# A change to a kernel

A Trainium2 kernel in raw Bass. Each change is traced through the code before it is run; then its result is given, and at the end why.

## The inputs

From the reference program:

~~~python
D_MODEL = 1024
BATCH = 1
SEQ = 256
DEPTH = 1
ATTN_GROUPS = ((128, 1), (512, 4), (2048, 16))
N_ATTN_GROUPS = len(ATTN_GROUPS)
ATTN_HEADS = 8
ATTN_HEAD_DIM = D_MODEL // 16
ATTN_GROUP_WIDTH = ATTN_HEADS * ATTN_HEAD_DIM
ATTN_QKV_WIDTH = N_ATTN_GROUPS * ATTN_GROUP_WIDTH
RET_HEADS = 4
RET_KEY_DIM = D_MODEL // 8
RET_VALUE_DIM = 2 * RET_KEY_DIM
RET_QK_WIDTH = RET_HEADS * RET_KEY_DIM
RET_V_WIDTH = RET_HEADS * RET_VALUE_DIM
RET_CHUNK = 128
N_BRANCHES = 2
IN_SPLITS = (ATTN_QKV_WIDTH, ATTN_QKV_WIDTH, ATTN_QKV_WIDTH,
             RET_QK_WIDTH, RET_QK_WIDTH, RET_V_WIDTH, RET_V_WIDTH,
             D_MODEL, D_MODEL)
IN_WIDTH = sum(IN_SPLITS)
N_EXPERT_GROUPS = 4
EXPERTS_PER_GROUP = 8
N_EXPERTS = N_EXPERT_GROUPS * EXPERTS_PER_GROUP
TOP_K_IN_GROUP = 2
EXPERT_FF = D_MODEL // 2
EPS = 1e-6
kernel_name = "hybrid_dilated_attn_retention_hmoe_block"
_drawn_inputs = setup_inputs
def setup_inputs(seed: int = 0) -> dict:
    key = jax.random.key(seed)
    ks = jax.random.split(key, 16)
    f32 = jnp.float32
    nrm = lambda k, shape, fan_in: jax.random.normal(k, shape, f32) * (fan_in ** -0.5)
    gain = lambda k, shape: 1.0 + 0.01 * jax.random.normal(k, shape, f32)
    return {
        "x": jax.random.normal(ks[0], (BATCH, SEQ, D_MODEL), f32),
        "g_mix": gain(ks[1], (DEPTH, D_MODEL)),
        "w_in": nrm(ks[2], (DEPTH, D_MODEL, IN_WIDTH), D_MODEL),
        "w_attn_branch": nrm(ks[3], (DEPTH, ATTN_GROUP_WIDTH, D_MODEL), ATTN_GROUP_WIDTH),
        "w_ret_branch": nrm(ks[4], (DEPTH, RET_V_WIDTH, D_MODEL), RET_V_WIDTH),
        "w_out": nrm(ks[5], (DEPTH, D_MODEL, D_MODEL), D_MODEL),
        "g_ffn": gain(ks[6], (DEPTH, D_MODEL)),
        "w_group_router": nrm(ks[7], (DEPTH, D_MODEL, N_EXPERT_GROUPS), D_MODEL),
        "b_group_router": 0.01 * jax.random.normal(ks[8], (DEPTH, N_EXPERT_GROUPS), f32),
        "w_expert_router": nrm(ks[9], (DEPTH, D_MODEL, N_EXPERTS), D_MODEL),
        "b_expert_router": 0.01 * jax.random.normal(ks[10], (DEPTH, N_EXPERTS), f32),
        "w_gate": nrm(ks[11], (DEPTH, N_EXPERTS, D_MODEL, EXPERT_FF), D_MODEL),
        "w_up": nrm(ks[12], (DEPTH, N_EXPERTS, D_MODEL, EXPERT_FF), D_MODEL),
        "w_down": nrm(ks[13], (DEPTH, N_EXPERTS, EXPERT_FF, D_MODEL), EXPERT_FF),
        "g_final": gain(ks[14], (D_MODEL,)),
    }
def setup_inputs(seed=0):
    import zlib
    import numpy as np
    out = dict(_drawn_inputs(seed))
    spreads = {}
    factors = {'b_group_router': 3.907, 'b_expert_router': 8.0, 'g_final': 33.124, 'g_ffn': 3.133}
    for name, (base, spread) in spreads.items():
        noise = np.random.default_rng([zlib.crc32(name.encode()), seed]).standard_normal(out[name].shape)
        drawn = base * np.exp(spread * noise) if base else spread * noise
        out[name] = __import__('jax').numpy.asarray(drawn.astype(out[name].dtype))
    for name, factor in factors.items():
        out[name] = (out[name] * factor).astype(out[name].dtype)
    return out
~~~

## The kernel

This version passes the check below. Parts that the changes do not touch are left out, as marked.

~~~python
from contextlib import ExitStack
import numpy as np
import concourse.bass as bass
from concourse import mybir
ALU = mybir.AluOpType
ACT = mybir.ActivationFunctionType
AX_X = mybir.AxisListType.X
F32 = mybir.dt.float32
F32R = mybir.dt.float32r
I32 = mybir.dt.int32
U32 = mybir.dt.uint32
BF16 = mybir.dt.bfloat16
P = 128
GROUPS = ((128, 1), (512, 4), (2048, 16))
HEADS = 8
HEAD_DIM = 64
# ... lines 17 to 20 left out
SLOTS = 32
TEAM = 4
# ... lines 23 to 30 left out
def hybrid_block(nc, x, g_mix, w_in, w_attn, w_ret, w_out, g_ffn, w_router, b_router,
                 w_gate, w_up, w_down, g_final, out):
    T, D = x.shape
    TT = T // P
    KT = D // P
    NG = len(GROUPS)
    AW = HEADS * HEAD_DIM
    RK = D // 8
    RV = 2 * RK
    E, _, FF = w_gate.shape
    FT = FF // P
    NP = E // TEAM
    PAIRS = HEADS // 2
    NR = N_GROUPS + E
    ROUNDS = T // SLOTS
# ... lines 46 to 51 stand in the diff
    COL_RQ = 3 * NG * AW
    COL_RK = COL_RQ + RET_HEADS * RK
    COL_RV = COL_RK + RET_HEADS * RK
    COL_RG = COL_RV + RET_HEADS * RV
    COL_GA = COL_RG + RET_HEADS * RV
    COL_GR = COL_GA + D
# ... lines 58 to 63 left out
    wd_v = w_down.rearrange("e (p c) d -> e p (c d)", p=P)
    attn_v = [w_in_v[:, :, c:c + NG * AW].rearrange("p k (g n) -> p k g n", g=NG) for c in (COL_Q, COL_K, COL_V)]
    qk_v = w_in_v[:, :, COL_RQ:COL_RV].rearrange("p k (h n) -> p k h n", h=2)
    gates_v = w_in_v[:, :, COL_GA:COL_GA + 2 * D].rearrange("p k (h n) -> p k h n", h=2)
    x_v = x.rearrange("(a p) d -> p a d", p=P)
    out_v = out.rearrange("(a p) d -> p a d", p=P)
    with ExitStack() as ctx:
        def sb(name, shape, dt=F32):
            return ctx.enter_context(nc.sbuf_tensor(name, shape, dt))
        def sem(name):
            return ctx.enter_context(nc.semaphore(name))
        ps = ctx.enter_context(nc.psum_tensor("ps", [P, 8, 512], F32))
        RAW = 1024
        ring_at = -(-nc.sbuf_base // 32) * 32
        ring = sb("ring", [P, 6, 4096])
# ... lines 79 to 83 left out
        xs = store[:, 0:TT * D].rearrange("p (a d) -> p a d", a=TT)
        oAT = nc.alloc_sbuf_tensor_at("oAT", [P, 2, PAIRS, T], F32R, offset=store_at + 4 * TT * D)
# ... lines 86 to 91 left out
        gain = sb("gain", [P, D])
        one_row = sb("one_row", [1, P])
        ident = sb("ident", [P, P])
        before = sb("before", [P, P], BF16)
# ... lines 96 to 105 left out
        d3_home = nc.alloc_sbuf_tensor_at("d3_home", [P, 2 * D], F32, offset=d3_at)
        AT_CROSS_ODD, AT_SAME, AT_FAR, AT_CROSS_EVEN = 0, 1, 2, 4
        table = bias_t[:, 0:(AT_CROSS_EVEN + 1) * P].rearrange("p (b q) -> p b q", q=P)
        BLOCKS = (((0, 0), (1, 0), (2, 0), (0, 1)), ((0, 0), (0, 1), (1, 1), (2, 1)))
# ... lines 110 to 112 left out
        slot_ids = sb("slot_ids", [P, ROUNDS * SLOTS])
        rev_ids = sb("rev_ids", [P, NR])
        ss = sb("ss", [P, 4, TT])
        ms = sb("ms", [P, 4, TT])
        rstd = sb("rstd", [P, 3, TT])
# ... lines 118 to 125 left out
        def carve(at):
            def take(n):
                at[0] += n
                return work[:, at[0] - n:at[0]]
# ... lines 130 to 134 left out
        junk = take(D)
# ... lines 136 to 150 left out
        x2 = take(TT * D).rearrange("p (a d) -> p a d", a=TT)
# ... lines 152 to 155 left out
        hid = take(FF)
        onehot = take(TT * P).rearrange("p (a s) -> p a s", a=TT)
        gated = take(TT * P).rearrange("p (a s) -> p a s", a=TT)
        d3_tail = take(2 * D)
        take = carve([0])
# ... lines 161 to 166 stand in the diff
        oRT_at = -(-nc.sbuf_base // 32) * 32
        oRT = sb("oRT", [P, 2, 2 * RET_HEADS, T], F32R)
        oRT_slot = nc.alloc_sbuf_tensor_at("oRT_slot", [P, 4096], F32, offset=oRT_at)
        spare = sb("spare", [P, 4096])
        stats = sb("stats", [P, 2 * TT, 6])
# ... lines 172 to 197 left out
        gatedT = sb("gatedT", [P, T])
        logitsT = gatedT[:, 0:P]
        started = nc.alloc_sbuf_tensor_at("started", [1, PASSES, NP], F32, offset=wr_at)[:, :, :]
        order_f = gatedT[0:1, 0:PASSES]
        begin_f = gatedT[0:1, PASSES:2 * PASSES]
        res = hn[:, :, :, :].rearrange("p a k q -> p a (k q)")
        s_x = [sem(f"s_x{t}") for t in range(TT)]
        s_gain, gain_psum, gain_ready = sem("s_gain"), sem("gain_psum"), sem("gain_ready")
# ... lines 206 to 223 left out
        stream_half, sq_half, ms_half = sem("stream_half"), sem("sq_half"), sem("ms_half")
# ... lines 225 to 227 left out
        sq_done = sem("sq_done")
        ms_done = sem("ms_done")
        rstd_done = sem("rstd_done")
# ... lines 231 to 262 left out
        xg_ev = sem("xg_ev")
        gate_part = sem("gate_part")
        gate_done, up_done, silu_done, hid_ready = sem("gate_done"), sem("up_done"), sem("silu_done"), sem("hid_ready")
        hidT_done, hidT_ev = sem("hidT_done"), sem("hidT_ev")
        pgt_done, pgt_ev = sem("pgt_done"), sem("pgt_ev")
# ... lines 268 to 275 stand in the diff
        Q_GATE = Q_RET + 3 * TWOS
        Q_ATTN = Q_GATE + GI
        Q_WRET = Q_ATTN + PAIRS // CH
        Q_OUT = Q_WRET + 2 * RET_HEADS // CH
        QUADS = Q_OUT + KT // CH
        W_A, W_R, W_G, W_B = 2 * NG * P, 4 * RV, 2 * 512, D
        def raw(s, n):
            return ring[:, 0, s * RAW:s * RAW + n]
# ... lines 284 to 288 left out
        slots = [ring[:, s, :] for s in range(6)] + [oRT_slot[:, :], mid[:, :], store[:, :], hT_slot[:, :],
                                                         spare[:, :]]
        MERGED = ((0, 1), (1, 2), (2, 4), (4, 6), (6, 8))
        G_AT, U_AT, D_AT = (3, 4, 5, 10), (7, 0, 1, 2), (8, 9, 6)
        def final_pass(eng):
            return eng.value_load(last_pass[0:1, 0:1], min_val=NP - 1, max_val=PASSES - 1)
        def bank(b, n=512):
            return ps[:, b, 0:n]
        def banks(b, n=1024):
            return ps[:, b:b + 2, :].rearrange("p b n -> p (b n)")[:, 0:n]
        def s_cols(u):
            return bank(u, UW)
        def by_parity(ap):
            return ap.rearrange("p (q a) -> p a q", a=TT)
        TURN_BANKS = 5
        def turned(k):
            at = k // TURN_BANKS * T
            return ps[:, NG + k % TURN_BANKS, at:at + T]
        block = ctx.enter_context(nc.Block())
        @block.sync
        def _(sp):
# ... lines 310 to 352 left out
            sp.dma_start(gain[:, :], wd_v[3][:, 3 * D:4 * D]).then_inc(early, 16)
            def first_home(at, end):
                sp.dma_start(d3_home[:, at:end], wd_v[3][:, at:end]).then_inc(early, 16)
# ... lines 356 to 366 left out
            def load_whole(p, view, at, js, loaded):
                for j in js:
                    sp.dma_start(slots[at[j]], expert(view, p, j)).then_inc(loaded, 16)
# ... lines 370 to 385 left out
            def load_tail(p, n, loaded):
                sp.dma_start(d3_tail[:, 0:n], expert(wd_v, p, 3)[:, 2 * D:2 * D + n]).then_inc(loaded, 16)
            def load_ups(p, done):
                sp.wait_ge(up_done, done)
                load_whole(p, wu_v, U_AT, range(TEAM), up_loaded)
            def load_downs(p, done, n_tail):
                sp.wait_ge(down_done[1], done)
                load_whole(p, wd_v, D_AT, (0, 1, 2), down_loaded)
                sp.dma_start(d3_home[:, :], expert(wd_v, p, 3)[:, 0:2 * D]).then_inc(down_loaded, 16)
# ... lines 395 to 397 left out
            for s in range(CH):
                sp.wait_ge(chunk_used, CH * (Q_OUT + 1) + s + 1)
                words = slice(s * RAW, (s + 1) * RAW)
# ... lines 401 to 405 left out
            load_tail(0, D, down_loaded)
            sp.wait_ge(first_ready, 1)
            q = sp.value_load(first_team[0:1, 0:1], min_val=0, max_val=1)
            sp.dma_start(d3_tail[:, D:2 * D], expert(wd_v, q, 3)[:, 3 * D:4 * D]).then_inc(tail_loaded, 16)
            for k, end, done, count in ((0, 2, gate_part, 1), (2, 4, gate_part, 2), (4, KT, gate_done, 1)):
                sp.wait_ge(done, count)
                for j in range(TEAM):
                    words = slice(k * FF, end * FF)
                    sp.dma_start(slots[G_AT[j]][:, words], expert(wg_v, q, j)[:, words]).then_inc(gate_loaded, 16)
            load_ups(q, 1)
            load_downs(q, 1, D)
# ... lines 417 to 420 left out
            n_last = final_pass(sp)
            with sp.Fori(1, n_last - 1) as n:
                p = team_of(n + 1)
                sp.wait_ge(gate_done, n + 1)
                load_whole(p, wg_v, G_AT, range(TEAM), gate_loaded)
                load_ups(p, n + 1)
                load_downs(p, n + 1, 2 * D)
            q = NP - 1
            sp.wait_ge(gate_done, n_last)
            load_whole(q, wg_v, G_AT, range(TEAM), gate_loaded)
            sp.wait_ge(up_done, n_last)
            load_whole(q, wu_v, U_AT, range(TEAM), up_loaded)
            sp.wait_ge(down_done[1], n_last)
            def last_piece(j, at, n_words, loaded):
                if j < 3:
                    to = slots[D_AT[j]][:, at:at + n_words]
                else:
                    to = d3_home[:, at:at + n_words] if at < 2 * D else d3_tail[:, at - 2 * D:at - 2 * D + n_words]
                sp.dma_start(to, expert(wd_v, q, j)[:, at:at + n_words]).then_inc(loaded, 16)
            for j in range(TEAM):
                last_piece(j, 0, 2 * D, last_down[1])
            for j in range(TEAM):
                last_piece(j, 2 * D, D, last_down[2])
            for h in range(2):
                for j in range(TEAM):
# ... lines 446 to 452 stand in the diff
        @block.gpsimd
        def _(pool):
            link, _n = chain(pool, pool_chain, 0)
            link(pool.memset(ident[:, :], 0.0))
            pool.affine_select(out=ident[:, :], in_=ident[:, :], compare_op=ALU.not_equal, fill=1.0, base=0,
# ... lines 458 to 460 left out
            def inv_root(n):
                for t in range(TT):
                    pool.wait_ge(ms_done, TT * n + t + 1)
                    pool.tensor_tensor(out=rstd[:, n, t:t + 1], in0=ms[:, n, t:t + 1], in1=half_neg[:, 0:1],
                                       op=ALU.pow).then_inc(rstd_done, 1)
# ... lines 466 to 476 left out
            pool.iota(slot_ids[:, :], pattern=[[1, ROUNDS * SLOTS]], base=1, channel_multiplier=0,
# ... lines 478 to 488 left out
            for at, n, ahead in ((AT_CROSS_ODD, 2, -1), (AT_CROSS_EVEN, 1, 1)):
                near = table[:, at:at + n, :]
# ... lines 491 to 507 left out
        def _(act):
            act.dma_start(mix_k[:, :], g_mix.rearrange("(p k) -> p k", k=KT)).then_inc(s_mix, 16)
            def high(Q, s, n):
# ... lines 511 to 514 left out
                act.activation(high_of, raw(s, n), ACT.Copy).then_inc(hi_ready, 1)
            for t in range(TT):
                act.wait_ge(s_x[t], 16)
                if t > 0:
                    act.wait_ge(sq_done, t)
                act.activation(junk, xs[:, t, :], ACT.Square, accum_out=ss[:, 0, t:t + 1]).then_inc(sq_done, 1)
            high(0, 0, W_A)
            act.wait_ge(s_mix, 16)
            for m in range(CH):
                for k in (2 * m, 2 * m + 1):
# ... lines 525 to 527 left out
                    act.activation(hT[:, 0, k, :], turned(k), ACT.Copy, scale=mix_k[:, k:k + 1]).then_inc(hT_act, 1)
                if m < CH - 1:
                    high(0, m + 1, W_A)
            def attention(i, n_next):
# ... lines 532 to 534 left out
                act.activation(qT, ps[:, 0:NG, 0:T].rearrange("p g (q a) -> p g a q", a=TT), ACT.Copy,
                               scale=float(HEAD_DIM) ** -0.5).then_inc(aq_first, 1)
                for s in range(CH - 1):
                    high(3 * i + 2, s, W_A)
                for g in range(NG):
# ... lines 540 to 543 left out
                    act.activation(kT[:, g, :, :], by_parity(bank(NG + g, T)), ACT.Copy).then_inc(ak_first, 1)
                high(3 * i + 2, CH - 1, W_A)
                for u in range(4):
                    act.wait_ge(as_ready, 4 * i + u + 1)
                    act.activation(probs[u], probs[u], ACT.Exp, bias=negmax[:, u:u + 1],
                                   accum_out=den[:, u:u + 1]).then_inc(ap_ready, 1)
                for u in range(2):
                    act.wait_ge(apt_done, 4 * i + u + 1)
                    act.activation(probsT[u], s_cols(u), ACT.Copy).then_inc(apt_act, 1)
# ... lines 553 to 557 left out
                at = slice(i, i + 1) if isinstance(i, int) else bass.ds(i, 1)
                act.activation(oAT[:, 0, at, :].rearrange("p c (q a) -> p c a q", a=TT),
                               bank(4, T).rearrange("p (c a q) -> p c a q", c=1, a=TT), ACT.Copy).then_inc(aoT_hi, 1)
# ... lines 561 to 563 left out
            def turned_high(i):
                act.wait_ge(roT_done, i + 1)
                act.activation(oRT[:, 0, 4 * i:4 * i + 4, :].rearrange("p a t -> p (a t)"), banks(4),
                               ACT.Copy).then_inc(roT_hi, 1)
            act.wait_ge(age_done, 1)
            for h in range(RET_HEADS):
                act.activation(decay[:, h, :], age[:, :], ACT.Exp,
                               scale=float(np.log1p(-2.0 ** (-5.0 - h)))).then_inc(decay_done, 1)
            for i in range(TWOS):
# ... lines 573 to 575 left out
                act.activation(qkR.rearrange("p a t -> p (a t)"), banks(0), ACT.Copy).then_inc(rqk_ev, 1)
# ... lines 577 to 587 left out
                act.activation(vR.rearrange("p a t -> p (a t)"), banks(2), ACT.Copy).then_inc(rv_ev, 1)
# ... lines 589 to 593 left out
            for q in range(GI):
# ... lines 595 to 597 left out
                for a, dst in ((0, gateA), (1, gateR)):
                    act.activation(dst[:, 2 * q:2 * q + 2, :].rearrange("p c t -> p (c t)"), bank(2 * (q % 2) + a),
# ... lines 600 to 605 left out
            for u, (a, e) in enumerate(MERGED):
                high(Q_OUT + u // CH, u % CH, W_B)
                act.wait_ge(b_sum, u + 1)
                act.activation(merged_hi[:, a:e, :], merged[:, a:e, :], ACT.Copy).then_inc(b_hi, 1)
            for s in range(1, CH):
                high(Q_OUT + 1, s, W_B)
            def square_rows(t):
                act.wait_ge(sq_done, TT + t)
                act.wait_ge(x2_ev, 2 * t + 2)
                act.activation(hn[:, t, :, :].rearrange("p k q -> p (k q)"), x2[:, t, :], ACT.Square,
                               accum_out=ss[:, 1, t:t + 1]).then_inc(sq_done, 1)
            square_rows(0)
            for h in range(2):
                act.wait_ge(hT_psum, TURN_BANKS + 2 * h + 2)
                act.activation(h2T[:, 4 * h:4 * h + 4, P:2 * P], ps[:, 2 + h, :].rearrange("p (k t) -> p k t", k=4),
                               ACT.Copy).then_inc(hT_act, 1)
            square_rows(1)
            for t in range(TT):
                act.wait_ge(rstd_done, TT + t + 1)
                act.activation(hn[:, t, :, :], x2[:, t, :].rearrange("q (p k) -> q k p", k=KT), ACT.Copy,
                               scale=rstd[:, 1, t:t + 1]).then_inc(hn_done, 1)
            for t in range(TT):
                act.wait_ge(d_route, 1)
                act.activation(ra[:, t, 0:N_GROUPS], ra[:, t, 0:N_GROUPS], ACT.Exp,
# ... lines 630 to 641 stand in the diff
            act.dma_start(gain[0:1, :], g_final.unsqueeze(0)).then_inc(s_gain, 16)
            for h in range(2):
# ... lines 644 to 671 stand in the diff
            def low(Q, s, n):
                dve.wait_ge(hi_ready, CH * Q + s + 1)
                if is_in_place(Q):
                    dve.tensor_tensor(low_part[:, s, 0:n], raw(s, n), high_part[:, s, 0:n].bitcast(F32),
                                      ALU.subtract).then_inc(lo_ready, 1)
# ... lines 677 to 686 left out
            for g in range(1, NG):
                link(dve.tensor_single_scalar(resid_i, dist_i, GROUPS[g][1] - 1, ALU.bitwise_and))
                link(dve.tensor_copy(resid_f, resid_i))
                dve.scalar_tensor_tensor(table[:, AT_FAR + g - 1, :], resid_f, MASKED, dist, ALU.mult,
                                         ALU.add).then_inc(dil_done, 1)
                dve.wait_ge(dil_done, g)
            def mean_square(t):
                dve.wait_ge(sq_done, t + 1)
                dve.tensor_scalar(ms[:, 0, t:t + 1], ss[:, 0, t:t + 1], 1.0 / D, EPS, ALU.mult, ALU.add).then_inc(ms_done, 1)
            def norm_rows(t, cols):
                dve.wait_ge(rstd_done, t + 1)
                dve.tensor_scalar(normed[:, t, cols], xs[:, t, cols], rstd[:, 0, t:t + 1], None, ALU.mult).then_inc(normed_done, 1)
            mean_square(0)
            norm_rows(0, slice(0, HALF))
            mean_square(1)
            norm_rows(0, slice(HALF, D))
            norm_rows(1, slice(0, D))
            dve.wait_ge(s_mix, 16)
            for s in range(CH):
                low(0, s, W_A)
                for k in (2 * s, 2 * s + 1):
                    dve.wait_ge(hT_act, k + 1)
                    dve.scalar_tensor_tensor(hT[:, 1, k, :], turned(k), mix_k[:, k:k + 1], hT[:, 0, k, :].bitcast(F32), ALU.mult, ALU.subtract).then_inc(hT_dve, 1)
            def attention(i, n_next):
# ... lines 711 to 713 left out
                for g in range(NG):
                    dve.scalar_tensor_tensor(qT[:, g, :, :], by_parity(bank(g)[:, T:2 * T]), float(HEAD_DIM) ** -0.5,
                                             qT[:, g, :, :], ALU.mult, ALU.add).then_inc(aq_ev, 1)
                for s in range(CH):
                    if s == 2:
                        for g in range(NG):
                            dve.wait_ge(ak_first, NG * i + g + 1)
                            dve.tensor_tensor(kT[:, g, :, :], by_parity(bank(NG + g)[:, T:2 * T]), kT[:, g, :, :], ALU.add).then_inc(ak_ev, 1)
                    low(3 * i + 2, s, W_A)
                def normalise(u):
# ... lines 724 to 726 left out
                    dve.tensor_scalar(probs[u], probs[u], rden[:, u:u + 1], None, ALU.mult).then_inc(ap_norm, 1)
                dve.wait_ge(bias_done, NG)
                for u in range(4):
                    at = (1 - u // 2) * P
                    dve.wait_ge(as_done, 4 * i + u + 1)
                    dve.scalar_tensor_tensor(probs[u], bias_t[:, at:at + UW], slope[:, u % 2:u % 2 + 1], s_cols(u),
                                             ALU.mult, ALU.add).then_inc(as_chain, 1)
# ... lines 734 to 739 left out
                dve.tensor_scalar(slope[:, :], slope[:, :], 2.0 ** (-16.0 / HEADS), None, ALU.mult).then_inc(slope_chain, 1)
# ... lines 741 to 748 left out
                at = slice(i, i + 1) if isinstance(i, int) else bass.ds(i, 1)
# ... lines 750 to 763 left out
            for i in range(TWOS):
# ... lines 765 to 801 left out
                dve.tensor_tensor(oR, oR, swish, ALU.mult).then_inc(r_out, 1)
                low(Q_RET + 3 + 3 * i, 3, n_next)
            for q in range(GI):
                for s in range(CH):
                    low(Q_GATE + 1 + q, s, W_G if q < GI - 1 else W_B)
                if q == 0:
# ... lines 808 to 810 left out
                    dve.tensor_tensor(wr[:, :, :], wr[:, :, :], gain_k[:, :].unsqueeze(2).to_broadcast([P, KT, NR]),
                                      ALU.mult).then_inc(wr_ready, 1)
# ... lines 813 to 815 left out
            for b in range(KT // 2):
# ... lines 817 to 820 left out
                dve.tensor_tensor(merged[:, 2 * b:2 * b + 2, :], ps[:, 4 + b, :].rearrange("p (c t) -> p c t", c=2),
                                  gateA[:, 2 * b:2 * b + 2, :], ALU.mult).then_inc(bA_ev, 1)
# ... lines 823 to 825 left out
            def weigh_branch(u):
# ... lines 827 to 832 left out
                dve.tensor_tensor(gateR[:, tiles, :], ps[:, 0:KT // 2, :].rearrange("p b (c t) -> p (b c) t", c=2)[:, tiles, :],
                                  gateR[:, tiles, :], ALU.mult).then_inc(b_tmp, 1)
# ... lines 835 to 865 left out
            for t in range(TT):
                for h in range(2):
# ... lines 868 to 871 left out
                    cols = slice(h * HALF, (h + 1) * HALF)
                    dve.tensor_tensor(x2[:, t, cols], bank(4 + 2 * t + h), xs[:, t, cols], ALU.add).then_inc(x2_ev, 1)
# ... lines 874 to 877 left out
            for t in range(TT):
                dve.wait_ge(sq_done, TT + t + 1)
# ... lines 880 to 886 left out
            dve.wait_ge(rstd_done, 2 * TT)
# ... lines 888 to 919 left out
            dve.scalar_tensor_tensor(pos[:, :, :], pp, 1.0, sel[:, :, :], ALU.add, ALU.mult).then_inc(weighted, 1)
# ... lines 921 to 928 left out
            def weigh_tokens(p, n):
                dve.wait_ge(P_built, TT * n + TT)
                for t in range(TT):
                    dve.tensor_tensor(gated[:, t, :].rearrange("p (j s) -> p j s", j=TEAM),
                                      onehot[:, t, :].rearrange("p (j s) -> p j s", j=TEAM), each(gate, t, p),
                                      ALU.mult).then_inc(Pg_built, 1)
            def evict_part(u):
                dve.wait_ge(gather_part, u + 1)
                steps = slice(2 * u, 2 * u + 2)
                dve.tensor_tensor(xg[:, steps, :], bank(u % 2, 2 * P).rearrange("p (k s) -> p k s", k=2),
                                  gain_s[:, steps].unsqueeze(2).to_broadcast([P, 2, P]), ALU.mult).then_inc(xg_ev, 1)
            def evict_gather(n):
                for h in range(2):
                    dve.wait_ge(gather_done, 2 * n - 1 + h)
                    steps = slice(4 * h, 4 * h + 4)
                    dve.tensor_tensor(xg[:, steps, :], bank(h).rearrange("p (k s) -> p k s", k=4),
                                      gain_s[:, steps].unsqueeze(2).to_broadcast([P, 4, P]), ALU.mult).then_inc(xg_ev, 1)
            def finish_pass(n):
                dve.wait_ge(silu_done, n + 1)
                dve.wait_ge(up_done, n + 1)
                dve.tensor_tensor(hid, sg, bank(3), ALU.mult).then_inc(hid_ready, 1)
                dve.wait_ge(pgt_done, n + 1)
                dve.tensor_copy(gatedT[:, :], bank(1, T)).then_inc(pgt_ev, 1)
# ... lines 952 to 955 left out
            link(dve.tensor_reduce(fuller[:, :], ps[0:NP, 2, 0:TEAM], AX_X, ALU.max))
            dve.tensor_scalar(first_team[:, :], fuller[0:1, :], float(SLOTS), None, ALU.is_le).then_inc(first_ready, 1)
# ... lines 958 to 960 left out
            link(dve.tensor_scalar(begun[:, :], slot_ids[0:NP, 0:ROUNDS * SLOTS:SLOTS], fuller[:, 0:1], None, ALU.is_le))
# ... lines 962 to 968 left out
            link(dve.tensor_tensor(r1[:, 9, :], r1[:, 9, :], r1[:, 2, :], ALU.mult))
            link(dve.reciprocal(r1[:, 10, :], r1[:, 9, :]))
            dve.tensor_tensor(oh1[:, :, :], choice[:, 0, :, :], per_row(10, E), ALU.mult).then_inc(weighted, 1)
            link(dve.tensor_tensor(r1[:, 11, :], r1[:, 10, :], r1[:, 6, :], ALU.mult))
            link(dve.tensor_tensor(oh2[:, :, :], choice[:, 1, :, :], per_row(11, E), ALU.mult))
# ... lines 974 to 989 left out
            order_link(dve.tensor_tensor(started, started, begins, ALU.mult))
            order_link(dve.tensor_reduce(begin_f, started, AX_X, ALU.max))
            order_link(dve.scalar_tensor_tensor(begin_f, slot_ids[0:1, 0:PASSES], -1.0, begin_f, ALU.add, ALU.subtract))
            dve.tensor_scalar(order[:, 1, :], begin_f, float(SLOTS), None, ALU.mult).then_inc(order_ready, 1)
            dve.wait_ge(order_ready, 2)
            dve.wait_ge(sched_ready, 2)
            finish_pass(0)
            with dve.Fori(1, final_pass(dve) + 1) as n:
                p = dve.value_load(order[0:1, 0, bass.ds(n, 1)], min_val=0, max_val=NP - 1)
                at = dve.value_load(order[0:1, 1, bass.ds(n, 1)], min_val=0, max_val=(ROUNDS - 1) * SLOTS)
                place_tokens(p, at)
                weigh_tokens(p, n)
                evict_gather(n)
                finish_pass(n)
# ... lines 1004 to 1025 stand in the diff
                return pe.matmul(o, lhsT=l, rhs=r, start=start, stop=stop, skip_group_check=shared)
            def mm3(o, l, r, start):
                mm(o, l[0], r[0], start, False, True)
                mm(o, l[0], r[1], False, False, True)
                return mm(o, l[1], r[0], False, False, True)
            def unread(n):
                for _i in range(n):
                    mm(ps[:, 0, 0:P], ident[:, :], ident[:, :], True, True)
# ... lines 1034 to 1056 left out
            def rows(outs, own_bank, tokens=lambda t: slice(t * P, (t + 1) * P)):
# ... lines 1058 to 1070 left out
            def dual_columns(b, tile_done=None):
                def use(s, w, kks=range(2)):
                    last = tile_done is not None and s == CH - 1
                    for outer in range(NG) if last else kks:
                        for inner in kks if last else range(NG):
                            c, kk = (outer, inner) if last else (inner, outer)
                            k = 2 * s + kk
                            hi, lo = (w[a][:, kk, c * P:(c + 1) * P] for a in range(2))
                            mm(ps[:, b + c, :].rearrange("p (a t) -> p a t", a=2), hi, hT[:, :, k, :], k == 0, False, True)
                            ins = mm(ps[:, b + c, 0:T], lo, hT[:, 0, k, :], False, False, True)
                        if last and outer < NG - 1:
# ... lines 1082 to 1084 left out
            with pe.Fori(0, PAIRS) as i:
# ... lines 1086 to 1099 left out
                for t in range(TT):
                    for g in range(NG):
                        for j in range(2):
                            dims = slice(j * HEAD_DIM, (j + 1) * HEAD_DIM)
                            o = s_cols(2 * t + j).rearrange("p (b q) -> p b q", q=P)
                            at = BLOCKS[t].index((g, t))
# ... lines 1106 to 1144 left out
            for i in range(TWOS):
# ... lines 1146 to 1150 left out
                for j in range(2):
                    mm(ps[:, j, 0:T], qkR[:, 2 + j, 0:P], qkR[:, j, :], True, True)
                    mm(ps[:, j, T:T + P], qkR[:, 2 + j, P:T], qkR[:, j, P:T], True, True).then_inc(rat_done, 1)
# ... lines 1154 to 1157 left out
                for j in range(2):
# ... lines 1159 to 1161 left out
                    mm(ps[:, 2 + j, RV:2 * RV], attR[j][:, 2 * P:3 * P], v1, False, True).then_inc(ry_done, 1)
# ... lines 1163 to 1189 left out
            def project_out(j0):
                def use(s, w):
                    j = j0 + s
                    pe.wait_ge(b_ready, sum(a <= j for a, _e in MERGED))
                    for t in range(TT):
                        for h in range(2):
                            tokens = slice(t * P, (t + 1) * P)
                            ins = mm3(ps[:, 4 + 2 * t + h, :], [merged_hi[:, j, tokens], merged_lo[:, j, tokens]],
                                      [w[a][:, 0, h * HALF:(h + 1) * HALF] for a in range(2)], j == 0)
# ... lines 1199 to 1204 left out
            for h in range(2):
                for t in range(TT):
                    pe.wait_ge(x2_ev, 2 * t + h + 1)
                    for k in range(4):
                        at = h * HALF + k * P
                        ins = pe.transpose(ps[:, 2 * t + h, k * P:(k + 1) * P], x2[:, t, at:at + P], ident[:, :])
                    ins.then_inc(hT_psum, 1)
            pe.wait_ge(wr_ready, 1)
            for k in range(KT):
# ... lines 1214 to 1216 left out
                for t in range(TT):
                    ins = mm(ps[t * 64:t * 64 + NR, 0, 0:P], wr[:, k, :], h2T[:, k, t * P:(t + 1) * P], k == 0, k == KT - 1)
# ... lines 1219 to 1221 left out
            def begin_sum(t, h):
                mm(ps[:, 4 + 2 * t + h, :], ident[:, :], x2[:, t, h * HALF:(h + 1) * HALF], True, False, True)
# ... lines 1224 to 1227 left out
            for place in range(2):
                pe.wait_ge(choice_ready, place + 1)
                mm(ps[:, 1, 0:E], before[:, :], choice[:, place, 0, :], place == 0, False, True)
                mm(ps[:, 1, E:2 * E], ones[:, :], choice[:, place, 0, :], False, False, True)
                ins = mm(ps[:, 1, E:2 * E], before[:, :], choice[:, place, 1, :], False, place == 1, True)
            ins.then_inc(pos_done, 1)
            pe.wait_ge(sel_ready, 2)
            chosen = sel_all[:, :].rearrange("p (n j) -> p j n", j=TEAM)
            for j in range(TEAM):
                ins = mm(ps[0:NP, 2, j:j + 1], chosen[:, j, :], ones[:, 0:1], True, True)
            ins.then_inc(cnt_done, 1)
# ... lines 1239 to 1244 stand in the diff
                        rows_j = slice(j * SLOTS, (j + 1) * SLOTS)
                        ins = mm(ps[rows_j, b, :], left[:, k, rows_j], w[j][k][:, cols], k == 0, k == n_steps - 1)
                return ins
            def steps_of(home, n_words, n):
                return [home[:, k * n_words:(k + 1) * n_words] for k in range(n)]
            w_gate, w_up = ([steps_of(slots[a], FF, KT) for a in at] for at in (G_AT, U_AT))
            w_down = [steps_of(slots[a], D, FT) for a in D_AT] + [steps_of(d3_home, D, 2) + steps_of(d3_tail, D, 2)]
            w_down_first = w_down[:3] + [w_down[3][:3] + [gain[:, :]]]
            def one_pass(n, first=False, last=False):
                if not first:
                    pe.wait_ge(P_built, TT * n + TT)
                    pe.wait_ge(pgt_ev, n)
                def gather(steps, width):
                    for k in steps:
                        for t in range(TT):
                            ins = mm(ps[:, k // width % 2, k % width * P:(k % width + 1) * P], hn[:, t, k, :], onehot[:, t, :],
                                     t == 0, t == TT - 1)
                    return ins
                def gates(steps):
                    return team(2, w_gate, steps, xg, slice(0, FF), KT)
                if first:
                    def gather_pair(u, t):
                        for k in (2 * u, 2 * u + 1):
                            ins = mm(ps[:, u % 2, k % 2 * P:(k % 2 + 1) * P], hn[:, t, k, :], onehot[:, t, :],
# ... lines 1269 to 1277 left out
                    pe.wait_ge(early, 16 * (TEAM * PAIRS + GI + 4 + CH + 5))
# ... lines 1279 to 1292 left out
                    mm(ps[0:1, 3, 0:NP], rounds[:, :], ident_b[:, :], True, True)
                    mm(ps[0:1, 3, NP:2 * NP], rounds[:, :], before[0:NP, 0:NP], True, True).then_inc(sched_psum, 1)
# ... lines 1295 to 1298 left out
                else:
                    for h in range(2):
                        gather(range(4 * h, 4 * h + 4), 4).then_inc(gather_done, 1)
                    for h in range(2):
                        pe.wait_ge(yS_ev[h], n)
                        for t in range(TT):
                            scatter(h, t)
# ... lines 1306 to 1308 left out
                if first:
                    pe.wait_ge(sched_ready, 2)
                pe.wait_ge(up_loaded, 64 * n + 144)
                team(3, w_up, range(KT), xg, slice(0, FF), KT).then_inc(up_done, 1)
# ... lines 1313 to 1317 left out
                for f in range(FT):
                    ins = pe.transpose(ps[:, 0, f * P:(f + 1) * P], hid[:, f:FF:FT], ident[:, :])
                ins.then_inc(hidT_done, 1)
                pe.wait_ge(hidT_ev, n + 1)
                if not last:
                    pe.wait_ge(down_loaded, 80 * n + 80)
                for f in range(FT):
                    if last and f in (0, 2):
                        pe.wait_ge(last_down[max(f, 1)], 16 * TEAM)
                    for h in range(2):
                        if last and f == FT - 1:
                            if h == 1:
                                pe.wait_ge(pgt_ev, n + 1)
# ... lines 1331 to 1338 stand in the diff
            pe.wait_ge(row_ready, 1)
            pe.wait_ge(s_gain, 16)
            pe.wait_ge(pgt_ev, 1)
            for h in range(2):
                mm(bank(h), one_row[:, :], gain[0:1, h * HALF:(h + 1) * HALF], True, True).then_inc(gain_psum, 1)
            pe.wait_ge(gain_ready, 2)
            pe.wait_ge(tail_loaded, 16)
            n_last = final_pass(pe)
# ... lines 1347 to 1356 stand in the diff
    import concourse.bacc as _bacc
    from concourse.bass_utils import run_bass_kernel_spmd as _run
    nc = _bacc.Bacc("TRN2", target_bir_lowering=False, num_devices=1, dynamic_dma_scratch_size=1024)
    given = {
        "x": np.asarray(x)[0],
# ... lines 1362 to 1371 left out
        "w_down": np.asarray(w_down)[0],
# ... lines 1373 to 1381 left out
~~~

## The check

Each version is built for the chip and then run in the instruction-level simulator with its race detector on. The run must end, and the outputs must be finite and agree with the reference within bounds. A version can fail by a data race, a semaphore race, a deadlock, NaN or inf, wrong values, a read of memory that it has not written, or a refusal by the build. The simulator fills memory that was never written with NaN and refuses most reads of bytes that still belong to an earlier tile.

## Change 1, to the kernel above

~~~diff
--- before.py
+++ after.py
@@ -46,6 +46,7 @@
     PASSES = ROUNDS * NP
     CH = 4
     HALF = D // 2
+    QUARTER = D // 4
     assert TEAM * SLOTS == P
     assert TT == 2 and KT == 8 and RK == P and HALF == 512 and FT * P == 512 and E == N_GROUPS * PER_GROUP
     COL_Q, COL_K, COL_V = 0, NG * AW, 2 * NG * AW
@@ -161,6 +162,7 @@
         hidT = take(FT * P).rearrange("p (f s) -> p f s", f=FT)
         take = carve([KT * P])
         yS = take(D)
+        squares = ring[:, 4, 0:4 * HALF].rearrange("p (a n) -> p a n", a=4)
         negmax = sb("negmax", [P, 4])
         den = sb("den", [P, 4])
         rden = sb("rden", [P, 4])
@@ -268,8 +270,9 @@
         down_done = [sem(f"down_done{h}") for h in range(2)]
         yS_ev = [sem(f"yS_ev{h}") for h in range(2)]
         stream_done = sem("stream_done")
+        down_part, yS_last = sem("down_part"), sem("yS_last")
         weighed = [sem(f"weighed{t}") for t in range(TT)]
-        fin = [sem(f"fin{t}") for t in range(TT)]
+        fin = [[sem(f"fin{t}_{h}") for h in range(2)] for t in range(TT)]
         GI = D // 256
         Q_RET = 3 * PAIRS
         TWOS = RET_HEADS // 2
@@ -446,7 +449,7 @@
                     last_piece(j, 3 * D + h * HALF, HALF, last_down_h[h])
             for t in range(TT):
                 for h in range(2):
-                    sp.wait_ge(fin[t], h + 1)
+                    sp.wait_ge(fin[t][h], 1)
                     cols = slice(h * HALF, (h + 1) * HALF)
                     sp.dma_start(out_v[:, t, cols], res[:, t, cols]).then_inc(s_out, 16)
             sp.wait_ge(s_out, 16 * TT * 2)
@@ -630,12 +633,15 @@
                                accum_out=r1[:, 2, t:t + 1]).then_inc(gexp, 1)
             act.wait_ge(d_route, 2)
             act.activation(r1[:, 6, :], r1[:, 5, :], ACT.Exp).then_inc(e2exp, 1)
-            def one_pass(n):
+            def square_half(h, t):
+                return act.activation(squares[:, 2 * t + h, :], bank(4 + 2 * t + h), ACT.Square,
+                                      accum_out=ss[:, 3 - h, t:t + 1])
+            def one_pass(n, last=False):
                 act.wait_ge(gate_done, n + 1)
                 act.activation(sg, bank(2), ACT.Silu).then_inc(silu_done, 1)
                 act.wait_ge(hidT_done, n + 1)
                 act.activation(hidT.rearrange("p f s -> p (f s)"), bank(0), ACT.Copy).then_inc(hidT_ev, 1)
-                for h in range(2):
+                for h in range(1 if last else 2):
                     act.wait_ge(down_done[h], n + 1)
                     act.activation(yS[:, h * HALF:(h + 1) * HALF], bank(2 + h), ACT.Copy).then_inc(yS_ev[h], 1)
             one_pass(0)
@@ -644,28 +650,27 @@
                 act.wait_ge(gain_psum, h + 1)
                 act.activation(gain[:, h * HALF:(h + 1) * HALF], bank(h), ACT.Copy).then_inc(gain_ready, 1)
             act.wait_ge(sched_ready, 2)
-            with act.Fori(1, final_pass(act) + 1) as n:
+            n_last = final_pass(act)
+            with act.Fori(1, n_last) as n:
                 one_pass(n)
-            def square_half(h, t):
-                ins = act.activation(junk[:, h * HALF:(h + 1) * HALF], bank(4 + 2 * t + h), ACT.Square,
-                                     accum_out=ss[:, 3 - h, t:t + 1])
-                return ins
-            act.wait_ge(sq_done, 2 * TT)
-            for t in range(TT):
-                act.wait_ge(stream_half, t + 1)
-                if t > 0:
-                    act.wait_ge(sq_half, t)
-                square_half(0, t).then_inc(sq_half, 1)
-            for t in range(TT):
-                act.wait_ge(stream_done, t + 1)
-                if t > 0:
-                    act.wait_ge(sq_done, 2 * TT + t)
-                square_half(1, t).then_inc(sq_done, 1)
-            act.wait_ge(rstd_done, 2 * TT + 1)
-            for h in range(2):
+            one_pass(n_last, last=True)
+            act.wait_ge(stream_half, 1)
+            square_half(0, 0).then_inc(sq_half, 1)
+            act.wait_ge(down_part, 1)
+            act.activation(yS[:, HALF:HALF + QUARTER], ps[:, 3, 0:QUARTER], ACT.Copy).then_inc(yS_last, 1)
+            act.wait_ge(down_done[1], n_last + 1)
+            act.activation(yS[:, HALF + QUARTER:D], ps[:, 3, QUARTER:HALF], ACT.Copy).then_inc(yS_last, 1)
+            act.wait_ge(stream_done, 1)
+            square_half(1, 0).then_inc(sq_done, 1)
+            act.wait_ge(stream_half, 2)
+            square_half(0, 1).then_inc(sq_half, 1)
+            act.wait_ge(stream_done, 2)
+            square_half(1, 1).then_inc(sq_done, 1)
+            for t, h, n_weighed in ((0, 1, 2), (1, 0, 1)):
                 cols = slice(h * HALF, (h + 1) * HALF)
-                act.wait_ge(weighed[0], h + 1)
-                act.activation(res[:, 0, cols], res[:, 0, cols], ACT.Copy, scale=rstd[:, 2, 0:1]).then_inc(fin[0], 1)
+                act.wait_ge(weighed[t], n_weighed)
+                act.wait_ge(rstd_done, 2 * TT + t + 1)
+                act.activation(res[:, t, cols], res[:, t, cols], ACT.Copy, scale=rstd[:, 2, t:t + 1]).then_inc(fin[t][h], 1)
         @block.vector
         def _(dve):
             link, _n = chain(dve, dve_chain, 0)
@@ -1004,22 +1009,28 @@
             def weigh(h, t):
                 cols = slice(h * HALF, (h + 1) * HALF)
                 dve.tensor_tensor(res[:, t, cols], bank(4 + 2 * t + h), gain[:, cols], ALU.mult).then_inc(weighed[t], 1)
-            dve.wait_ge(gain_ready, 2)
-            for t in range(TT):
+            def mean_of_half(t):
                 dve.wait_ge(sq_half, t + 1)
-                weigh(0, t)
                 dve.tensor_scalar(ms[:, 3, t:t + 1], ss[:, 3, t:t + 1], 1.0 / D, EPS, ALU.mult, ALU.add).then_inc(ms_half, 1)
-            for t in range(TT):
+            def mean_of_row(t):
                 dve.wait_ge(ms_half, t + 1)
                 dve.wait_ge(sq_done, 2 * TT + t + 1)
                 dve.scalar_tensor_tensor(ms[:, 2, t:t + 1], ss[:, 2, t:t + 1], 1.0 / D, ms[:, 3, t:t + 1],
                                          ALU.mult, ALU.add).then_inc(ms_done, 1)
-                weigh(1, t)
+            dve.wait_ge(gain_ready, 2)
+            mean_of_half(0)
+            weigh(0, 0)
+            mean_of_row(0)
+            weigh(1, 0)
+            dve.wait_ge(weighed[0], 1)
+            dve.wait_ge(rstd_done, 2 * TT + 1)
+            dve.tensor_scalar(res[:, 0, 0:HALF], res[:, 0, 0:HALF], rstd[:, 2, 0:1], None, ALU.mult).then_inc(fin[0][0], 1)
+            mean_of_half(1)
+            mean_of_row(1)
+            weigh(0, 1)
             dve.wait_ge(rstd_done, 2 * TT + 2)
-            for h in range(2):
-                cols = slice(h * HALF, (h + 1) * HALF)
-                dve.wait_ge(weighed[1], h + 1)
-                dve.tensor_scalar(res[:, 1, cols], res[:, 1, cols], rstd[:, 2, 1:2], None, ALU.mult).then_inc(fin[1], 1)
+            dve.scalar_tensor_tensor(res[:, 1, HALF:D], bank(7), rstd[:, 2, 1:2], gain[:, HALF:D], ALU.mult,
+                                     ALU.mult).then_inc(fin[1][1], 1)
         @block.tensor
         def _(pe):
             def mm(o, l, r, start, stop, shared=False):
@@ -1239,6 +1250,16 @@
             def scatter(h, t):
                 return mm(ps[:, 4 + 2 * t + h, :], gatedT[:, t * P:(t + 1) * P], yS[:, h * HALF:(h + 1) * HALF],
                           False, False, True)
+            def scatter_quarter(q, t):
+                cols = slice(q * QUARTER, (q + 1) * QUARTER)
+                return mm(ps[:, 4 + 2 * t, cols], gatedT[:, t * P:(t + 1) * P], yS[:, cols], False, False, True)
+            def last_team(q):
+                at = slice(q * QUARTER, (q + 1) * QUARTER)
+                cols = slice(HALF + q * QUARTER, HALF + (q + 1) * QUARTER)
+                for j in range(TEAM):
+                    rows_j = slice(j * SLOTS, (j + 1) * SLOTS)
+                    ins = mm(ps[rows_j, 3, at], hidT[:, FT - 1, rows_j], w_down[j][FT - 1][:, cols], False, False, True)
+                return ins
             def team(b, w, steps, left, cols, n_steps):
                 for k in steps:
                     for j in range(TEAM):
@@ -1331,8 +1352,12 @@
                                 pe.wait_ge(yS_ev[0], n + 1)
                                 scatter(0, 0).then_inc(stream_half, 1)
                             pe.wait_ge(last_down_h[h], 16 * TEAM)
-                        ins = team(2 + h, w_down_first if first else w_down, range(f, f + 1), hidT,
-                                   slice(h * HALF, (h + 1) * HALF), FT)
+                        if last and f == FT - 1 and h == 1:
+                            last_team(0).then_inc(down_part, 1)
+                            ins = last_team(1)
+                        else:
+                            ins = team(2 + h, w_down_first if first else w_down, range(f, f + 1), hidT,
+                                       slice(h * HALF, (h + 1) * HALF), FT - 1 if last and h == 1 else FT)
                         if f == FT - 1:
                             ins.then_inc(down_done[h], 1)
             one_pass(0, first=True)
@@ -1347,10 +1372,11 @@
             with pe.Fori(1, n_last) as n:
                 one_pass(n)
             one_pass(n_last, last=True)
-            scatter(0, 1).then_inc(stream_half, 1)
-            pe.wait_ge(yS_ev[1], n_last + 1)
-            for t in range(TT):
-                scatter(1, t).then_inc(stream_done, 1)
+            scatter_quarter(0, 1)
+            pe.wait_ge(yS_last, 2)
+            scatter(1, 0).then_inc(stream_done, 1)
+            scatter_quarter(1, 1).then_inc(stream_half, 1)
+            scatter(1, 1).then_inc(stream_done, 1)
 _OUT = (1, 256, 1024)
 def kernel(x, g_mix, w_in, w_attn_branch, w_ret_branch, w_out, g_ffn, w_group_router, b_group_router,
            w_expert_router, b_expert_router, w_gate, w_up, w_down, g_final):
~~~

### Trace

1. The hunks, in order.
 - `QUARTER = D // 4` = 256.
 - `squares`: a view of `ring[:, 4, 0:2048]`, seen as 4 x 512.
 - New semaphores `down_part` and `yS_last`; `fin` becomes four semaphores `fin[t][h]`.
 - The output loop on the sync queue waits `fin[t][h]` for 1.
 - Scalar engine: `square_half` writes `squares` instead of `junk`. `one_pass(last=True)` copies only yS half 0. The last pass leaves the loop. Half 1 of yS is copied in two quarters from bank 3. The tail order is rewritten.
 - Vector engine: `mean_of_half` and `mean_of_row`, a new tail order, and a fused final op on bank 7.
 - Tensor engine: `scatter_quarter` (banks 4 and 6) and `last_team` (bank 3 by 256-column quarters). In the last pass bank 3's group stops at FT-1 steps. The tail is rewritten.

2. Are the bytes of `squares` free? `G_AT = (3, 4, 5, 10)`, so slot 4 holds gate weights; `U_AT` and `D_AT` do not name it. The last load into it is `load_whole(q, wg_v, G_AT, range(TEAM), gate_loaded)` for pass n_last. The scalar engine passes `act.wait_ge(gate_done, n + 1)` with n = n_last before any square. The tensor engine's matmuls complete in program order, so all reads of that slot are over. No later load into it is printed. The four squares use rows 0, 2, 1 and 3 of the view, so no two overlap and dropping the waits that guarded `junk` costs nothing. The accumulators are `ss[:, 3, t]` and `ss[:, 2, t]`, all distinct. This closes.

3. The scalar loop: `act.Fori(1, n_last)` runs passes 1 to n_last-1, then `one_pass(n_last, last=True)`. Pass 0 came earlier, so the trips total as before. `yS_ev[0]` reaches n_last+1, which the tensor engine needs at `pe.wait_ge(yS_ev[0], n + 1)`. `yS_ev[1]` now stops at n_last. Its largest remaining wait is `pe.wait_ge(yS_ev[h], n)` with n = n_last, which is met. The removed wait for n_last+1 is replaced by `pe.wait_ge(yS_last, 2)`.

4. Bank 3's accumulation in the last pass: FT = 4. For f = 0, 1, 2, `team(3, ...)` has n_steps = 3, so k = 0 starts and k = 2 stops. At f = 3, `last_team(0)` and `last_team(1)` use start False, stop False, shared True, on columns 0:256 and 256:512. Does stopping early lose the sum? The Trainium skill's PSUM page says the last flag has no effect and a matmul without the first flag adds where the bit is set. The bits were set by f = 0 across all 512 columns. Weight columns `HALF + q * QUARTER` match, as do the `rows_j` outputs. The values are right.

5. Who uses bank 3 while `last_team` runs? The tensor engine issues:
 - `last_team(0).then_inc(down_part, 1)`: four matmuls, one per 32-row block, columns 0:256.
 - `ins = last_team(1)`: four matmuls on columns 256:512, with `down_done[1]` incremented on the last.
 
 There is no wait between the two. The scalar engine does `act.wait_ge(down_part, 1)` and then `act.activation(yS[:, HALF:HALF + QUARTER], ps[:, 3, 0:QUARTER], ACT.Copy)`. Is that read ordered against `last_team(1)`? Before it stands only `down_part` >= 1, which fires when `last_team(0)` ends. The wait for `down_done[1]` comes after the copy. The tensor engine waits on `yS_last` only after `last_team(1)` has been issued. So nothing orders the copy and `last_team(1)` either way.

6. Do disjoint columns save it? A bank is 512 fp32 words, and both accesses are in index 3 of `ps[P, 8, 512]`. The copy covers all 128 partitions; `last_team(1)` writes rows 0:32, 32:64, 64:96 and 96:128 in turn, so every quadrant is shared. The PSUM page states that a tensor-engine write and a scalar read in one bank and quadrant at the same time collide, at disjoint columns too, and that the hardware does not arbitrate. Could the scalar engine be late enough never to meet it? It may be held by `stream_half` and `square_half(0, 0)`, but `scatter(0, 0)` precedes `last_team`, and the tensor engine can wait on `last_down_h[1]` in between. The scalar engine can then already stand at `down_part` when `last_team(0)` ends, with four 256-column matmuls still to run. The overlap is the very purpose of the split. The finding stands: an unordered bank conflict on bank 3.

7. The second copy, columns 256:512, follows `down_done[1]` >= n_last+1, so the writes to bank 3 are over.

8. Bank 6: `scatter_quarter(0, 1)` and `scatter_quarter(1, 1)` write `ps[:, 6, 0:256]` and `256:512`; their sum is the old `scatter(0, 1)`. `stream_half` reaches 2 on the second, and the only reader first waits for 2. Bank 4 is read after `stream_half` 1 and not written again: for t = 1 the index is 4 + 2 = 6. Bank 5 is written by `scatter(1, 0)`, then `stream_done` 1; bank 7 by `scatter(1, 1)`, then `stream_done` 2. Each is read only afterwards.

9. Scalar squares against vector reads of those banks: `weigh(0, 0)` on bank 4 follows `sq_half` 1; `weigh(1, 0)` on bank 5 follows `sq_done` 5; `weigh(0, 1)` on bank 6 follows `sq_half` 2; the fused op on bank 7 follows `sq_done` 6. Scalar increments run in order: `sq_half` 1, `sq_done` 5, `sq_half` 2, `sq_done` 6. No conflict here.

10. Final scaling. Vector waits `weighed[0]` 1 and `rstd_done` 5, then scales `res[:, 0, 0:512]`. Scalar waits `weighed[0]` 2 for `res[:, 0, 512:1024]` and `weighed[1]` 1 with `rstd_done` 6 for `res[:, 1, 0:512]`. Vector writes `res[:, 1, 512:1024]` directly from bank 7 with one PSUM tensor, a pointer scalar and SBUF `gain`, which is legal. The four regions are disjoint and each increments its own `fin[t][h]` once.

11. Deadlock? Tensor waits `yS_last` 2, which needs `down_part` and `down_done[1]`, both issued earlier. Scalar's `square_half(0, 0)` needs `stream_half` 1, issued after `yS_ev[0]`, which scalar has already incremented. Vector's `mean_of_row(0)` needs `stream_done` 1 through scalar, after `yS_last` 2. `inv_root` waits `ms_done` 5 then 6, which vector supplies in that order. Every chain ends. The `inv_root(2)` call is in left-out lines and its body is unchanged.

12. Weighing: slot reuse, counts, accumulation and the tail order all hold. The one fault is step 5's read of bank 3 beside `last_team(1)`. Its bytes are disjoint, so values would agree if only bytes were compared; but the check names a PSUM bank conflict as a race, and neither engine waits for the other. The forecast is a race report on bank 3 in the last pass; the remaining doubt is whether the detector judges by bank or by bytes.

Verdict before the run: it fails with a data race (chance of passing: 27 in 100).

### Result

The version failed with a data race.

~~~text
PsumBankConflict: PSUM bank conflict (core 0): Activation READ(ps) and the earlier PE WRITE(ps) both use PSUM bank 3, partitions 0-31, and nothing orders them: the earlier instruction is PE instruction #2999 and engine Activation is only synchronized with PE instructions through #2998.
Prior Instruction I-4215 :  PE Matmult out=[dt.float32@ps_set+1792:[[4096, 32], [1, 256]]] in=[dt.float32@store_set+3840:[[4096, 128], [1, 256]], dt.float32@work_set+384:[[4608, 128], [1, 32]]] start_tensor_calc=False stop_tensor_calc=False tile_size=(128, 32) tile_position=(0, 0) 
Current Instruction I-1359 : ACT Activation wait:S[down_part]>=1 out=[dt.float32@work_set+1536:[[4608, 128], [1, 256]]] in=[dt.float32@ps_set+1536:[[4096, 128], [1, 256]], 0, 1, 0] func=ActivationFunctionType.Copy  update:S[yS_last]++1
~~~

## Trying a fix

Steps 5 and 6 found it: Activation I-1359, waiting only for `down_part`, reads bank 3 while PE #2999, the first matmul of `last_team(1)`, writes columns 256:512 on partitions 0-31. Giving the second quarter bank 0 from `f == 0` keeps the early copy.

~~~diff
--- before.py
+++ after.py
@@ -660,5 +660,5 @@
             act.activation(yS[:, HALF:HALF + QUARTER], ps[:, 3, 0:QUARTER], ACT.Copy).then_inc(yS_last, 1)
             act.wait_ge(down_done[1], n_last + 1)
-            act.activation(yS[:, HALF + QUARTER:D], ps[:, 3, QUARTER:HALF], ACT.Copy).then_inc(yS_last, 1)
+            act.activation(yS[:, HALF + QUARTER:D], ps[:, 0, QUARTER:HALF], ACT.Copy).then_inc(yS_last, 1)
             act.wait_ge(stream_done, 1)
             square_half(1, 0).then_inc(sq_done, 1)
@@ -1254,10 +1254,10 @@
                 cols = slice(q * QUARTER, (q + 1) * QUARTER)
                 return mm(ps[:, 4 + 2 * t, cols], gatedT[:, t * P:(t + 1) * P], yS[:, cols], False, False, True)
-            def last_team(q):
+            def last_team(q, f):
                 at = slice(q * QUARTER, (q + 1) * QUARTER)
                 cols = slice(HALF + q * QUARTER, HALF + (q + 1) * QUARTER)
                 for j in range(TEAM):
                     rows_j = slice(j * SLOTS, (j + 1) * SLOTS)
-                    ins = mm(ps[rows_j, 3, at], hidT[:, FT - 1, rows_j], w_down[j][FT - 1][:, cols], False, False, True)
+                    ins = mm(ps[rows_j, 3 * (1 - q), at], hidT[:, f, rows_j], w_down[j][f][:, cols], f == 0, f == FT - 1)
                 return ins
             def team(b, w, steps, left, cols, n_steps):
@@ -1353,10 +1353,12 @@
                                 scatter(0, 0).then_inc(stream_half, 1)
                             pe.wait_ge(last_down_h[h], 16 * TEAM)
-                        if last and f == FT - 1 and h == 1:
-                            last_team(0).then_inc(down_part, 1)
-                            ins = last_team(1)
+                        if last and h == 1:
+                            ins = last_team(0, f)
+                            if f == FT - 1:
+                                ins.then_inc(down_part, 1)
+                            ins = last_team(1, f)
                         else:
                             ins = team(2 + h, w_down_first if first else w_down, range(f, f + 1), hidT,
-                                       slice(h * HALF, (h + 1) * HALF), FT - 1 if last and h == 1 else FT)
+                                       slice(h * HALF, (h + 1) * HALF), FT)
                         if f == FT - 1:
                             ins.then_inc(down_done[h], 1)
~~~

`last_team(0, f)` fills bank 3 and `last_team(1, f)` bank 0, so the copy after `down_part` shares no bank with the remaining matmuls. Bank 0 is free: the `hidT_ev` wait precedes its first new write, and nothing printed uses it afterwards. Each quarter starts at `f == 0` and sums four steps; semaphore counts stay the same. The remaining risk is a fault later in the rewritten tail that this report hid. Chance of passing: 88 in 100.

The patched version passed the check.

The run confirms that separate banks for the two quarters remove the conflict and keep the outputs within bounds; the patched version was not run on a chip. The patch cures the fault and keeps the early copy. It costs 12 more matmul calls, since `f` = 0, 1 and 2 issue eight instead of four each. That nothing else uses bank 0 after the `hidT_ev` wait rests in part on left-out lines; the run reported no conflict there. The patch's own copy of `ps[:, 0, QUARTER:HALF]` follows `down_done[1]`.

## Why change 1 failed

The rule that decides the case is in the Trainium skill's PSUM page: engines must be kept apart by bank and quadrant, whichever columns they touch. Before the change, the scalar engine waited for `down_done[h]` at `n + 1` before it copied `bank(2 + h)`, so every write there was over. By that page, overlapping accesses raise `PSUM_COLLISION` and can return wrong data, so the fault is real on a chip whenever they overlap.

The trace in hindsight. The verdict was right. Steps 5 and 6 decided it and hold: the missing order after `down_part`, then the bank and quadrant rule. In the failing version `sq_done` ends at 6 and `yS_last` at 2. Step 8 speaks of "the only reader" of bank 6, but `weigh(0, 1)` on the vector engine reads it too, behind `sq_half` 2, as step 9 says. Step 12 says that the check names a PSUM bank conflict as a race; the printed check names only a data race and a semaphore race, and it is the result that shows the conflict counted as a data race. Neither error changes the verdict. Step 12's doubt, whether the detector judges by bank or by bytes, is settled: by bank and partitions. Step 11's `inv_root(2)` call rested on left-out lines. The pass of the patched version shows no second fault behind the first.

To carry over. When an accumulation is split so that another engine reads one part early, check every later matmul that writes the same PSUM bank and quadrant, at any columns: either the read must be ordered after it, or it must be ordered after the read.
